# A change to a kernel

A Trainium2 kernel in raw Bass for eight cores. Each change is traced through the code before it is run; then its result is given, and at the end why.

## The inputs

From the reference program:

~~~python
D_MODEL = 1024
BATCH = 8
SEQ = 2048
DEPTH = 2
DEC_BATCH = 128
DEC_SEQ = 8
PAST_LEN = 16384
PAGE_SIZE = 128
MIX_WIDTH = D_MODEL
POOL_WIDTH = MIX_WIDTH // 2
CONV_WIDTH = MIX_WIDTH - POOL_WIDTH
POOL_WINDOWS = (2, 4, 8, 16)
N_POOL_GROUPS = len(POOL_WINDOWS)
POOL_GC = POOL_WIDTH // N_POOL_GROUPS
POOL_BUF = max(POOL_WINDOWS) - 1
CONV_K = 3
CONV_BUF = CONV_K - 1
N_CONV_HEADS = 8
D_FF = 4 * D_MODEL
PLE_DIM = 256
IN_COLS = POOL_WIDTH + 3 * CONV_WIDTH
EPS = 1e-6
kernel_name = "hybrid_pool_shortconv_decoder_step"
def setup_inputs(seed: int = 0) -> dict:
    key = jax.random.key(seed)
    ks = jax.random.split(key, 24)
    n = lambda k, s, sc=1.0: jax.random.normal(k, s, jnp.float32) * sc
    return {
        "x_prompt": n(ks[0], (BATCH, SEQ, D_MODEL)),
        "x_sample": n(ks[1], (DEC_BATCH, DEC_SEQ, D_MODEL)),
        "state_pool": n(ks[2], (DEPTH, DEC_BATCH, POOL_BUF, POOL_WIDTH)),
        "state_conv": n(ks[3], (DEPTH, DEC_BATCH, CONV_BUF, CONV_WIDTH)),
        "p_prompt": n(ks[4], (DEPTH, BATCH, SEQ, PLE_DIM)),
        "p_sample": n(ks[5], (DEPTH, DEC_BATCH, DEC_SEQ, PLE_DIM)),
        "norm_mix": 1.0 + n(ks[6], (DEPTH, D_MODEL), 0.05),
        "w_in": n(ks[7], (DEPTH, D_MODEL, IN_COLS), D_MODEL ** -0.5),
        "pool_w": n(ks[8], (DEPTH, N_POOL_GROUPS, POOL_GC, POOL_GC), POOL_GC ** -0.5),
        "pool_scale": 1.0 + n(ks[9], (DEPTH, POOL_WIDTH), 0.1),
        "conv_w": n(ks[10], (DEPTH, CONV_K, CONV_WIDTH), CONV_K ** -0.5),
        "conv_b": n(ks[11], (DEPTH, CONV_WIDTH), 0.02),
        "w_out": n(ks[12], (DEPTH, MIX_WIDTH, D_MODEL), MIX_WIDTH ** -0.5),
        "norm_mlp": 1.0 + n(ks[13], (DEPTH, D_MODEL), 0.05),
        "w_up": n(ks[14], (DEPTH, D_MODEL, D_FF), D_MODEL ** -0.5),
        "w_down": n(ks[15], (DEPTH, D_FF, D_MODEL), D_FF ** -0.5),
        "norm_ple": 1.0 + n(ks[16], (DEPTH, D_MODEL), 0.05),
        "w_ple_gate": n(ks[17], (DEPTH, D_MODEL, D_MODEL), D_MODEL ** -0.5),
        "w_ple_proj": n(ks[18], (DEPTH, PLE_DIM, D_MODEL), PLE_DIM ** -0.5),
        "norm_f": 1.0 + n(ks[19], (D_MODEL,), 0.05),
    }
~~~

## The kernel

This version passes the check below. Parts that the changes do not touch are left out, as marked.

~~~python
import numpy as np
from contextlib import ExitStack
import concourse.bass as bass
import concourse.mybir as mybir
from concourse.bass_utils import run_bass_kernel_spmd
F32 = mybir.dt.float32
BF16 = mybir.dt.bfloat16
AF = mybir.ActivationFunctionType
ALU = mybir.AluOpType
NCORES = 8
D = 1024
KT = 8
# ... lines 13 to 16 left out
DEPTH = 2
# ... lines 18 to 25 left out
TW = [512, 512, 512, 512, 128]
TOFF = [0, 512, 1024, 1536, 2048]
NTOK = SEQ + NS
NT = 5
SMP = 4
NSLOT = 9
# ... lines 32 to 38 left out
def by_tile():
    return [(c, t) for grp in ([0, SMP], [1], [2], [3]) for c in range(KT) for t in grp]
def by_column():
# ... lines 42 to 48 stand in the diff
COMPLETES = {2: (0, 0), 3: (0, 1), 4: (1, 0), 7: (1, 1)}
FIRST_PART = {2: 1, 7: 5, 3: 6}
WEIGHT_SUM_OF = {5: 1, 6: 2, 7: 3, 3: 4}
TOKEN_SUM_OF = {5: 1, 6: 2, 7: 3, 4: 4}
def mlp_groups(l):
    return [(kind, l, q, p, two) for p in range(2) for q in range(4) for kind in ("uprod", "prod") for two in TWOS]
def group_keys(group):
    kind, l, q, p, two = group
    products = [(kind, l, q, p, mp, i) for i in PRODUCTS for mp in two]
    sample = [({"uprod": "up", "prod": "down"}[kind], l, q, c, SMP) for c in range(2 * two[0], 2 * two[0] + 4)] if p == 0 else []
    return sample + products if group == mlp_groups(l)[0] else products + sample
def mlp_keys(l):
    return [key for group in mlp_groups(l) for key in group_keys(group)]
def group_of(key):
    kind, l, q, p, mp, i = key
    return kind, l, q, p, TWOS[mp // 2]
def neighbour(group, by):
# ... lines 66 to 71 stand in the diff
def gate_order(l):
    alone = lambda t: [(c, t) for c in range(KT)]
    woven = []
# ... lines 75 to 92 left out
def weight_blocks():
    out = []
    for l in range(DEPTH):
        for half in range(2):
            out += [("in", l, part * 2 + half) for part in (0, 2, 3, 1)]
        out += [("out", l, i) for i in range(4)]
        for n in range(8):
            out += [("up", l, n * 4 + i) for i in range(2)]
            out += [("sum", l, i) for i in range(2)] if n == 0 else []
            out += [("up", l, n * 4 + i) for i in range(2, 4)]
            out += [("down", l, n * 4 + i) for i in range(4)]
        out += [("ple", l, 0)] + [("gate", l, i) for i in range(4)]
    return out
BLOCKS = weight_blocks()
BLOCK_NO = {b: i for i, b in enumerate(BLOCKS)}
def block_of(key):
    kind, l = key[0], key[1]
# ... lines 110 to 112 left out
    if kind in ("up", "down"):
        return (kind, l, key[2] * 4 + key[3] // 2)
    if kind in ("uprod", "prod"):
        return ({"uprod": "up", "prod": "down"}[kind], l, key[3] * 16 + key[2] * 4 + key[4])
    if kind == "ple":
        return ("ple", l, 0)
    return (kind, l, key[2] // 2)
def gathers(nm):
    return nm[2] != SMP and nm[:2] != ("mix", 0) and nm != ("fin", DEPTH - 1, 3) and not (nm[0] == "ple" and nm[2] in (2, 3))
def reduced(nm):
    return nm[2] == SMP and nm[0] in ("mlp", "ple")
def bunched(nm):
    return nm in (("mix", 1, SMP), ("fin", DEPTH - 1, SMP))
class Plan:
    def __init__(self):
        self.now, self.later, self.n = 0.0, [], 0
        self.bank, self.prior, self.held = {}, {}, set()
# ... lines 130 to 132 left out
        self.at = None
        self.slot, self.loads, self.slot_user, self.free = {}, {}, [None] * NSLOT, [True] * NSLOT
        self.before_load = {}
        self.issued, self.limit = 4, 4
        self.sums, self.rooted, self.waiting = {}, {}, {}
        self.lay_out()
    def take_bank(self, key, hold=False):
# ... lines 140 to 148 left out
        if key[0] in ("in", "out", "up", "down", "gate", "ple"):
            self.slot_user[self.slot[block_of(key)]] = key
        return b
    def more(self, limit=None):
# ... lines 153 to 160 stand in the diff
                self.loads.setdefault(self.at, []).append(blk)
            self.issued += 1
    def done_with(self, *blks):
        for blk in blks:
            self.free[self.slot[blk]] = True
            self.more()
    def put(self, *step):
        self.steps.setdefault(self.at, []).append(step)
# ... lines 169 to 171 left out
    def advance(self, by):
        to = self.now + by
        while self.later:
            it = min(self.later, key=lambda z: z[:2])
            if it[0] > to:
                break
# ... lines 178 to 187 left out
    def unit(self, key, t, n=KT):
        self.at = key
        self.advance(n * (TW[t] / 2400.0 + 0.0025))
    def follow(self, nm, k, wait, lag, pace, gap=1.5, then=None, head=None, slow=0.0, late=0.3, behind=None):
# ... lines 192 to 260 left out
        self.at = "end"
        self.drain()
    def first_half(self):
# ... lines 264 to 267 left out
        def group(g, t, banks):
# ... lines 269 to 283 left out
        self.at = ("first", "lead", 1)
# ... lines 285 to 289 left out
        self.at = ("first", "end", 1)
# ... lines 291 to 297 left out
        group(1, 3, (4, 2, 6, 0))
        self.next_bank = 3
        self.at = ("in", 0, "b", 1, 3)
        self.done_with(*BLOCKS[0:4])
    def in_stage(self, l):
        if l == 0:
            self.first_half()
        for half in in_halves(l):
            for grp in in_groups(l):
                if half == 1 and grp == [2]:
                    self.folds(l)
                for g in (2 * half, 2 * half + 1):
# ... lines 310 to 316 left out
            self.done_with(*[block_of(("in", l, p, 2 * half, 0)) for p in PARTS])
    def folds(self, l):
        def one(i):
            for gp in range(2):
                self.take_bank(("fold", l, i, gp))
                self.put("fold", l, i, gp)
        for i in range(4):
            self.after(2.0 + 2.5 * i, lambda i=i: one(i))
    def out_stage(self, l):
        def sums():
            for n, (j, half) in enumerate([(j, half) for j in range(1, 5) for half in range(2)]):
                self.after(0.6 + 0.7 * n, lambda j=j, half=half: self.put("tokens", "uprod", l, 0, 0, j, half))
        for c, t in by_tile():
            key = ("out", l, c, t)
            self.take_bank(key)
# ... lines 332 to 344 stand in the diff
        self.oldest = True
        for k in range(KT):
            self.follow(("mlp", l, 2), k, 6.0 + 7.0 * k, 5.0, 5.0, gap=6.0, slow=3.0)
            self.follow(("mlp", l, 3), k, 64.0 + 7.0 * k, 5.0, 5.0, gap=6.0, slow=3.0)
        tokens = [(j, half) for j in range(1, 5) for half in range(2)]
        for key in keys:
            small = key[0] in ("up", "down")
            if small:
                self.take_bank(key)
                if key[:3] == ("down", l, 3):
                    self.follow(("ple", l, SMP), key[3], 2.0, 8.0, 5.0, gap=6.0, late=5.0)
            else:
                kind, _, q, p, mp, i = key
                chain = ({"uprod": "uchain", "prod": "chain"}[kind], l, q, p, mp, CHAIN[i])
                if i in (1, 5, 2):
                    self.open.add(self.take_bank(chain))
                self.slot_user[self.slot[block_of(key)]] = key
                if i in WEIGHT_SUM_OF:
# ... lines 363 to 370 stand in the diff
            if not small and i in (4, 3, 2):
                self.open.discard(self.bank[chain])
                self.closed[self.bank[chain]] = self.now
            if last[block_of(key)] == key:
                self.done_with(block_of(key))
            if key == ("down", l, 3, KT - 1, SMP):
                for k in range(KT):
                    self.follow(("ple", l, 0), k, 12.0 + 6.0 * k, 5.0, 5.0, gap=6.0, slow=3.0)
                    self.follow(("ple", l, 1), k, 66.0 + 6.0 * k, 5.0, 5.0, gap=6.0, slow=3.0)
# ... lines 380 to 387 stand in the diff
            joined = ("fin" if last else "mix", l if last else l + 1, 1) if t == SMP else None
            nm = ("fin", l, t) if last else ("mix", l + 1, t)
            self.take_bank(("gate", l, c, t))
            self.take_bank(("ple", l, c, t))
            if last:
                later = t == 3 and on_pool(c, t)
                pace = {SMP: 0.5, 1: 1.1, 2: 1.3, 3: 0.6}.get(t, 2.0)
                self.follow(nm, c, max(3.0, 10.7 - 0.86 * c) if t == 0 else 4.4 if later else 3.0, 3.5 if t == 3 else 4.5, pace, gap=1.0 if t == 3 else 1.5, then="store", head=joined)
            else:
                pace = 0.9 if t == SMP else 2.4 if t == 3 else 2.0
                self.follow(nm, c, max(3.0, 10.7 - 0.86 * c) if t == 0 else 3.0, 4.5, pace, gap=10.0 if t == 3 else 1.5, head=joined,
                            slow=3.0 if t == 3 else 0.0)
            self.unit(("gate", l, c, t), t, 10)
            if c % 2 and t == 3:
                self.done_with(("gate", l, c // 2))
                if c == KT - 1:
                    self.done_with(("ple", l, 0))
PLAN = Plan()
def norm_column(nm):
    return {"mix": V_NMIX + nm[1] * 8, "mlp": V_NMLP + nm[1] * 8, "ple": V_NPLE + nm[1] * 8, "fin": V_NF}[nm[0]]
class Signal:
    def __init__(self, nc, es, name, known, by=1):
        self.sem, self.name, self.by, self.n = es.enter_context(nc.semaphore(name)), name, by, 0
        self.known, self.seen = None if known is None else known[name], {}
    def up(self, key=None):
        self.n += self.by
        self.seen[key] = self.n
        return self.by
    def at(self, key):
        return 1 if self.known is None else self.known[key]
def program(known):
    nc = bass.Bass("TRN2", target_bir_lowering=False)
    dt_in = lambda name, shape: nc.dram_tensor(name, shape, F32, kind="ExternalInput").ap()
    dt_out = lambda name, shape: nc.dram_tensor(name, shape, F32, kind="ExternalOutput").ap()
# ... lines 422 to 434 left out
    y_p = dt_out("y_p", [4, 128, KT, 512])
    y_s = dt_out("y_s", [128, KT, NS])
    npp = dt_out("npp", [DEPTH, 128, 4, POOL_BUF])
# ... lines 438 to 443 stand in the diff
    with es:
        sb = lambda name, shape, dt: es.enter_context(nc.sbuf_tensor(name, shape, dt))
        h = [sb(f"h{t}", [128, KT, TW[t]], F32) for t in range(NT)]
        xn = [sb(f"xn{t}", [128, KT, TW[t]], BF16) for t in range(NT)]
        fm_all = sb("fm", [128, KT * NTOK], BF16)
        fm = [fm_all[:, KT * TOFF[t]:KT * (TOFF[t] + TW[t])].rearrange("p (k n) -> p k n", k=KT) for t in range(NT)]
        ring = sb("ring", [128, NSLOT, KT * 256], BF16)
# ... lines 451 to 475 left out
        TOKENS = {"uprod": {1: in_pE[:, 0:2048], 2: in_pE[:, 2048:4096], 4: in_arena[:, 0:2048]},
                  "prod": {1: spare[:, 0:2048], 2: spare[:, 2048:4096], 4: spare[:, 4096:6144]}}
        PART = [{1: af(1024, 512), 5: af(1536, 512), 6: spare[:, 6144:7168].bitcast(F32)},
# ... lines 479 to 484 left out
        first_sq += [fm[t][:, k, :] for t in (2, 3) for k in (2, 3)]
        made = []
        def signal(name, by=1):
            made.append(Signal(nc, es, name, known, by))
            return made[-1]
        full = signal("full")
        sq, root, cE, cCV, zf, part, relu, fsq, sig, fold, scaled = [signal(n) for n in ("sq", "root", "cE", "cCV", "zf", "part", "relu", "fsq", "sig", "fold", "scaled")]
        sqv, xnd, cvp, win, tap, hres, tsum, whole, fsv, wsv, prod, pws, summed = [signal(n) for n in ("sqv", "xnd", "cvp", "win", "tap", "hres", "tsum", "whole", "fsv", "wsv", "prod", "pws", "summed")]
        const, add, eh_in, eh_out, kE, kS, kCV, cvh, hpool, rooted, wsum = [signal(n) for n in ("const", "add", "eh_in", "eh_out", "kE", "kS", "kCV", "cvh", "hpool", "rooted", "wsum")]
# ... lines 494 to 499 stand in the diff
        vcol = lambda c: vec[:, c:c + 1]
        stored_before = {SMP: 0, 2: SMP, 3: 1}
        root_copy = {2: Z_T, 3: EH[:].rearrange("p a b -> p (a b)")[:, 0:512]}
        def wcol(blk, cc, k):
            o = (cc * KT + k) * 128 if blk[0] == "in" else k * 256 + cc * 128
# ... lines 505 to 514 stand in the diff
                blk = block_of((kind, l, q, p, mp, 1))
                s = slot_in[plan.slot[blk]]
                e.wait_ge(s.sem, s.at(blk))
# ... lines 518 to 533 stand in the diff
            if j == 3:
# ... lines 535 to 541 stand in the diff
            name, l, t = nm
            if name == "mlp":
                return hres, ("out", l, k, t)
            if name == "ple":
                return hres, ("down", l, 3, k, SMP) if t == SMP else completing("prod", l, 3, k, t)
            lg = l if name == "fin" else l - 1
            return (hpool, (lg, k, t)) if on_pool(k, t) else (hres, ("gate", lg, k, t))
        def read_by(key):
# ... lines 550 to 557 left out
            if kind in ("out", "down"):
                return hres, key
            if kind == "chain":
                return hres, ("prod",) + key[1:5] + ({"a": 4, "b": 3, "e": 2}[key[5]],)
            if kind == "uchain":
                _, l, q, p, mp, ch = key
                return (fsq, ("up", l, q, 2 * mp + 1, PAIRS[p][0])) if ch == "a" else (whole, ("uprod",) + key[1:5] + ({"b": 3, "e": 2}[ch],))
            if kind == "up":
                return fsq, key
            if kind == "gate":
                return sig, key
            if kind == "ple":
                _, l, c, t = key
                return (prod, (l, c, t)) if on_pool(c, t) else (hres, ("gate", l, c, t))
# ... lines 572 to 574 left out
        gathered = [("mlp", 0), ("ple", 0), ("mix", 1), ("mlp", 1), ("ple", 1), ("fin", 1)]
# ... lines 576 to 611 left out
        def tensor_program(e):
# ... lines 613 to 617 left out
            def weights_in(key, cc):
                blk = block_of(key)
                s = slot_in[plan.slot[blk]]
                e.wait_ge(s.sem, s.at(blk))
                if cc and BLOCK_NO[blk] < 4:
                    e.wait_ge(late_in[BLOCK_NO[blk]].sem, late_in[BLOCK_NO[blk]].at(blk))
            def product(key, cc, act, t, ready=None, n=KT):
                b, tw, blk = bank[key], TW[t], block_of(key)
# ... lines 626 to 630 left out
                mm.then_inc(full.sem, full.up(key))
# ... lines 632 to 635 left out
            def warm(i, n):
# ... lines 637 to 640 left out
                mm.then_inc(full.sem, full.up(key))
            def sum_squares(nm, q, first, last, k=None):
                b, tw = bank[("stat", nm)], TW[nm[2]]
                mm = e.matmul(ps[b][:, 0:tw], lhsT=ones[:], rhs=q[:, 0:tw], start=first, stop=last)
                mm.then_inc(full.sem, full.up(("stat", nm, k)))
            def behind(key):
                for step in steps.get(key, ()):
# ... lines 648 to 667 left out
                    elif step[0] == "fold":
                        _, l, i, gp = step
                        blk = ("out", l, i)
                        s = slot_in[plan.slot[blk]]
                        bank_free(step)
                        if gp == 0:
                            e.wait_ge(s.sem, s.at(blk))
# ... lines 675 to 679 left out
                        mm.then_inc(full.sem, full.up(step))
# ... lines 681 to 700 left out
            def lead(t, order):
                for i, k in order:
# ... lines 703 to 710 left out
                    if k == KT - 1:
                        mm.then_inc(full.sem, full.up(key))
            def share(key):
                kind, l, q, p, mp, i = key
                chain = ({"uprod": "uchain", "prod": "chain"}[kind], l, q, p, mp, CHAIN[i])
                group, blk, b = group_of(key), block_of(key), bank[chain]
# ... lines 717 to 720 left out
                else:
                    before = key[:5] + (IN_CHAIN_BEFORE[i],)
                    if kind == "prod":
                        e.wait_ge(hres.sem, hres.at(before))
                    elif i == 4:
                        e.wait_ge(whole.sem, whole.at(before))
# ... lines 727 to 730 left out
                if i in WEIGHT_SUM_OF:
                    s, at = weight_sum_ready(WEIGHT_SUM_OF[i], group, mp)
                    e.wait_ge(s.sem, s.at(at))
                if mp == 0 and (kind == "prod" or q == 0):
                    if i in TOKEN_SUM_OF:
                        e.wait_ge(tsum.sem, tsum.at((kind, l, q, p, TOKEN_SUM_OF[i], 1)))
# ... lines 737 to 743 stand in the diff
                    if i in WEIGHT_SUM_OF:
                        w = weight_sum(l, WEIGHT_SUM_OF[i], mp)[:, k * 128:k * 128 + 128]
                    else:
                        w = weight_part(blk, 1 if i == 4 else 0, 0 if i == 1 else 1)[:, k, :]
# ... lines 748 to 752 left out
                mm.then_inc(full.sem, full.up(key))
# ... lines 754 to 779 left out
            for l in range(DEPTH):
# ... lines 781 to 801 left out
                for key in mlp_keys(l):
                    if key[0] in ("uprod", "prod"):
                        share(key)
                    else:
# ... lines 806 to 808 left out
                        if key[0] == "down" and c == 0:
                            e.wait_ge(fsq.sem, fsq.at(("up", l, q, KT - 1, t)))
                        product(key, c % 2, xn if key[0] == "up" else fm, t, normed(("mlp", l, t)) if key[:4] == ("up", l, 0, 0) else None)
                    behind(key)
                for c, t in gate_order(l):
# ... lines 814 to 824 left out
                    mm.then_inc(full.sem, full.up(key2))
                    behind(key)
            behind("end")
        def scalar_program(e):
            def take_root(nms):
                for nm in nms:
                    b, tw = bank[("stat", nm)], TW[nm[2]]
                    e.wait_ge(full.sem, full.at(("stat", nm, KT - 1 if nm[:2] == ("mix", 0) else None)))
# ... lines 833 to 842 left out
            def behind(key):
                for step in steps.get(key, ()):
                    if step[0] == "sq":
# ... lines 846 to 852 left out
                        if not gathers(nm):
                            if k == 0 and nm[0] == "fin":
                                e.wait_ge(full.sem, full.at(("gate", DEPTH - 1, KT - 1, 0)))
# ... lines 856 to 868 left out
                    elif step[0] == "fold":
                        _, l, i, gp = step
                        e.wait_ge(full.sem, full.at(step))
                        e.activation(out=ring[:, plan.slot[("out", l, i)], gp * 512:gp * 512 + 512], in_=ps[bank[step]][:], func=AF.Copy).then_inc(fold.sem, fold.up(step))
            def first_squares(nm, ks):
# ... lines 874 to 878 left out
                for k in ks:
                    e.wait_ge(x_part(t, k).sem, 16)
                    n = 8 * t + k
                    if n >= 10:
                        m = n - 10
                        e.wait_ge(full.sem, full.at(("stat", ("mix", 0, m // 8), m % 8)))
                    e.activation(out=first_sq[n % 10], in_=h[t][:, k, :], func=AF.Square).then_inc(sq.sem, sq.up((nm, k)))
            def copy_u(x):
                l, g, t = x
                b, tw = bank[("in", l, "u", g, t)], TW[t]
                e.wait_ge(full.sem, full.at(("in", l, "u", g, t)))
                was = u_before(x)
                if was:
                    e.wait_ge(win.sem, win.at(was))
                    if was[2] == SMP:
                        e.wait_ge(eh_out.sem, eh_out.at(was))
                    else:
                        e.wait_ge(kE.sem, kE.at(was))
# ... lines 897 to 900 left out
            def copy_c(x):
                l, g, t = x
                b, tw = bank[("in", l, "c", g, t)], TW[t]
                e.wait_ge(full.sem, full.at(("in", l, "c", g, t)))
                was = c_before(x)
                if was:
                    e.wait_ge(tap.sem, tap.at(("y",) + was))
                    e.wait_ge(kCV.sem, kCV.at(was))
                    e.wait_ge(zf.sem, zf.at(was))
                if x == (1, 0, 0):
                    e.wait_ge(prod.sem, prod.at((0, 7, 3)))
# ... lines 912 to 916 left out
            def first_tap(x):
# ... lines 918 to 921 left out
                was = c_last(x)
                if was:
                    e.wait_ge(tap.sem, tap.at(("y",) + was))
# ... lines 925 to 966 left out
            for l in range(DEPTH):
# ... lines 968 to 981 left out
                def copy_part(key):
                    kind, _, q, p, mp, i = key
                    group = neighbour(group_of(key), -1)
                    while group and group[0] != "uprod":
                        group = neighbour(group, -1)
                    if group:
                        _, _, wq, wp, two = group
                        dm, dt = COMPLETES[{1: 2, 5: 7, 6: 3}[i]]
                        s, at = squared(l, wq, 2 * two[mp % 2] + dm, PAIRS[wp][dt])
                        e.wait_ge(s.sem, s.at(at))
                    elif (i, mp % 2) == (1, 0):
                        e.wait_ge(tap.sem, tap.at(("y",) + last_in(l)))
                        e.wait_ge(kCV.sem, kCV.at(last_in(l)))
                    elif (i, mp % 2) == (5, 1):
                        e.wait_ge(st_nps.sem, st_nps.at(l))
                    elif (i, mp % 2) == (6, 1) and l + 1 < DEPTH:
                        e.wait_ge(pws.sem, pws.at(l + 1))
                    e.wait_ge(full.sem, full.at(key))
                    e.activation(out=PART[mp % 2][i], in_=ps[bank[("uchain", l, q, p, mp, CHAIN[i])]][:], func=AF.Copy).then_inc(part.sem, part.up(key))
                def relu_squared(q, p, two, i):
                    dm, dt = COMPLETES[i]
                    t = PAIRS[p][dt]
                    for mp in two:
                        key = ("uprod", l, q, p, mp, i)
                        if i == 4:
                            e.wait_ge(full.sem, full.at(key))
                            x = ps[bank[("uchain", l, q, p, mp, "a")]][:]
                        else:
                            e.wait_ge(whole.sem, whole.at(key))
                            x = PART[mp % 2][FIRST_PART[i]]
                        e.activation(out=x, in_=x, func=AF.Relu).then_inc(relu.sem, relu.up(key))
                    for mp in two:
                        key = ("uprod", l, q, p, mp, i)
                        x = ps[bank[("uchain", l, q, p, mp, "a")]][:] if i == 4 else PART[mp % 2][FIRST_PART[i]]
                        e.wait_ge(relu.sem, relu.at(key))
                        e.activation(out=tokens_of("prod", p)[dt][:, 2 * mp + dm, :], in_=x, func=AF.Square).then_inc(fsq.sem, fsq.up(("up", l, q, 2 * mp + dm, t)))
                for key in mlp_keys(l):
                    if key[0] == "uprod":
# ... lines 1020 to 1027 stand in the diff
                        e.wait_ge(full.sem, full.at(key))
                        e.activation(out=x, in_=x, func=AF.Relu).then_inc(relu.sem, relu.up(key))
                        e.wait_ge(relu.sem, relu.at(key))
                        e.activation(out=fm[t][:, c, :], in_=x, func=AF.Square).then_inc(fsq.sem, fsq.up(key))
                    behind(key)
                for c, t in gate_order(l):
                    key = ("gate", l, c, t)
                    b, tw, i = bank[key], TW[t], g_turns[key]
                    e.wait_ge(full.sem, full.at(key))
                    if i >= 2:
                        e.wait_ge(prod.sem, prod.at(g_keys[i - 2][1:]))
# ... lines 1039 to 1044 left out
        def vector_program(e):
            def apply(nm, k):
# ... lines 1047 to 1057 left out
                e.scalar_tensor_tensor(out=dst, in0=h[t][:, k, :], scalar=vcol(norm_column(nm) + k), in1=ps[b][:, 0:tw],
                                       op0=ALU.mult, op1=ALU.mult).then_inc(xnd.sem, xnd.up((nm, k)))
            def behind(key):
                for step in steps.get(key, ()):
                    if step[0] == "apply" and not applied_on_pool(step[1], step[2]):
# ... lines 1063 to 1069 stand in the diff
                        e.wait_ge(sq.sem, sq.at((nm, KT - 2)))
                        e.tensor_reduce(out=ssum7, in_=sqs[:, 0:KT - 1, :].rearrange("p k n -> p n k"), axis=mybir.AxisListType.X, op=ALU.add).then_inc(summed.sem, summed.up())
                        e.wait_ge(sq.sem, sq.at((nm, KT - 1)))
                        e.wait_ge(summed.sem, summed.n)
                        e.tensor_tensor(out=ssum[:], in0=ssum7, in1=sqs[:, KT - 1, :], op=ALU.add).then_inc(summed.sem, summed.up(nm))
            def token_sums(kind, l, q, p, j, half):
                lo, hi = tokens_of(kind, p)
                k = 2 * half
                block = lambda x, lower: x[:, 4 * lower + k:4 * lower + k + 2, :].rearrange("p k n -> p (k n)")
                T = lambda j: token_sum(j, kind, p, k, 2)
                if kind == "uprod":
                    if (p, j, half) == (0, 1, 0):
                        e.wait_ge(kE.sem, kE.at((l, 3, 3)))
                        e.wait_ge(eh_out.sem, eh_out.at((l, 3, SMP)))
                        e.wait_ge(kS.sem, kS.at((l, 3, 2)))
                        e.wait_ge(kCV.sem, kCV.at(last_in(l)))
                    if (j, half) == (1, 0):
# ... lines 1087 to 1093 stand in the diff
                    e.wait_ge(tsum.sem, tsum.at((kind, l, q, p, j // 2, half)))
                a = block(lo, 1) if j == 4 else block(hi, 0 if j == 1 else 1)
                b = {1: block(lo, 0), 3: block(hi, 0)}[j] if j % 2 else T(j // 2)
                e.tensor_tensor(out=T(j), in0=a, in1=b, op=ALU.subtract).then_inc(tsum.sem, tsum.up((kind, l, q, p, j, half)))
            def product_cv(x):
# ... lines 1099 to 1101 left out
                e.wait_ge(full.sem, full.at(("in", l, "v", g, t)))
                if t == SMP:
                    c3 = cv_tok(CV_of(x))[:, :, CONV_BUF:CR]
                    e.tensor_tensor(out=c3, in0=c3, in1=rows(ps[b][:, 0:tw]), op=ALU.mult).then_inc(cvp.sem, cvp.up(x))
                else:
                    c2 = CV_of(x)[:, CONV_BUF:CONV_BUF + tw]
                    e.tensor_tensor(out=c2, in0=c2, in1=ps[b][:, 0:tw], op=ALU.mult).then_inc(cvp.sem, cvp.up(x))
            def windows(x):
# ... lines 1110 to 1114 left out
                if t == SMP:
                    tok = lambda T: e_tok(T)[:, :, POOL_BUF:ER]
                    prev, n, out = e_tok(E)[:, :, POOL_BUF - 1:ER - 1], NSEQ * ER, rows(fm[t][:, g, :])
                else:
                    tok = lambda T: T[:, HE:HE + tw]
                    prev, n, out = E[:, HE - 1:HE + tw - 1], HE + tw, fm[t][:, g, :]
# ... lines 1121 to 1145 left out
                e.scalar_tensor_tensor(out=out, in0=tok(src), scalar=1.0 / w, in1=tok(E), op0=ALU.mult, op1=ALU.subtract).then_inc(win.sem, win.up(x if t else None))
                if t == 0:
# ... lines 1148 to 1150 left out
                    e.tensor_tensor(out=src[:, HE:HE + w - 1], in0=src[:, HE:HE + w - 1], in1=invcnt[:, 0:w - 1], op=ALU.mult).then_inc(win.sem, win.up())
                    e.wait_ge(win.sem, win.n)
                    e.tensor_tensor(out=out[:, 0:w - 1], in0=src[:, HE:HE + w - 1], in1=E[:, HE:HE + w - 1], op=ALU.subtract).then_inc(win.sem, win.up(x))
            def rest_of_conv(x):
# ... lines 1155 to 1158 left out
                for o in (1, 0):
                    if o == 0:
                        e.wait_ge(tap.sem, tap.n)
                    e.scalar_tensor_tensor(out=Z_T[:, 0:m], in0=CV_of(x)[:, o:o + m], scalar=vcol(cw + 4 * o), in1=Z_T[:, 0:m],
                                           op0=ALU.mult, op1=ALU.add).then_inc(tap.sem, tap.up())
                b = bank[("in", l, "b", g, t)]
                e.wait_ge(full.sem, full.at(("in", l, "b", g, t)))
                e.wait_ge(tap.sem, tap.n)
                if t == SMP:
                    e.tensor_tensor(out=rows(fm[t][:, 4 + g, :]), in0=cv_tok(Z_T)[:, :, 0:DSEQ], in1=rows(ps[b][:, 0:TW[t]]), op=ALU.mult).then_inc(tap.sem, tap.up(("y",) + x))
                else:
                    e.tensor_tensor(out=fm[t][:, 4 + g, :], in0=Z_T[:, 0:TW[t]], in1=ps[b][:, 0:TW[t]], op=ALU.mult).then_inc(tap.sem, tap.up(("y",) + x))
            def scale_pool_w(l, src):
                e.wait_ge(pw_in.sem, pw_in.at(l))
                for g in range(4):
                    e.tensor_scalar(out=pwb[:, g, :], in0=src[:, g * 128:(g + 1) * 128], scalar1=vcol(V_PSC + l * 4 + g), scalar2=0.5 if g == 0 else 1.0,
                                    op0=ALU.mult, op1=ALU.mult).then_inc(pws.sem, pws.up(l))
# ... lines 1176 to 1178 left out
            def first_square(t, k):
                n = 8 * t + k
                e.wait_ge(x_part(t, k).sem, 16)
                if n >= 10:
                    m = n - 10
                    e.wait_ge(full.sem, full.at(("stat", ("mix", 0, m // 8), m % 8)))
                e.tensor_tensor(out=first_sq[n % 10], in0=h[t][:, k, :], in1=h[t][:, k, :], op=ALU.mult).then_inc(sqv.sem, sqv.up((("mix", 0, t), k)))
# ... lines 1186 to 1217 left out
            for l in range(DEPTH):
                for half in in_halves(l):
                    for grp in in_groups(l):
                        for g in (2 * half, 2 * half + 1):
# ... lines 1222 to 1230 left out
                def residual(key, c, t):
                    e.wait_ge(full.sem, full.at(key))
                    e.tensor_tensor(out=h[t][:, c, :], in0=h[t][:, c, :], in1=ps[bank[key]][:, 0:TW[t]], op=ALU.add).then_inc(hres.sem, hres.up(key))
# ... lines 1234 to 1236 left out
                def whole_part(key):
                    kind, _, q, p, mp, i = key
                    x = PART[mp % 2][FIRST_PART[i]]
                    e.wait_ge(part.sem, part.at(key[:5] + (FIRST_PART[i],)))
# ... lines 1241 to 1250 stand in the diff
                    if key[0] == "down":
                        residual(key, key[3], SMP)
                    elif key[0] == "up":
                        behind(key)
                    elif key[0] == "uprod":
# ... lines 1256 to 1269 stand in the diff
                        dm, dt = ADDED_TO[i]
# ... lines 1271 to 1278 stand in the diff
                    tw, b2 = TW[t], bank[("ple", l, c, t)]
                    G = G_T[g_turns[key] % 2][:, 0:tw]
                    e.wait_ge(sig.sem, sig.at(key))
                    e.wait_ge(full.sem, full.at(("ple", l, c, t)))
                    if on_pool(c, t):
# ... lines 1284 to 1286 left out
                        e.tensor_tensor(out=TMP_T[i % 2][:, 0:tw], in0=G, in1=ps[b2][:, 0:tw], op=ALU.mult).then_inc(prod.sem, prod.up((l, c, t)))
                    else:
                        e.tensor_tensor(out=ps[b2][:, 0:tw], in0=G, in1=ps[b2][:, 0:tw], op=ALU.mult).then_inc(prod.sem, prod.up((l, c, t)))
                        e.wait_ge(prod.sem, prod.n)
                        e.tensor_tensor(out=h[t][:, c, :], in0=h[t][:, c, :], in1=ps[b2][:, 0:tw], op=ALU.add).then_inc(hres.sem, hres.up(key))
                    behind(key)
            behind("end")
        def gpsimd_program(e):
            def load(blk):
                kind, l, i = blk
                s = plan.slot[blk]
                user = plan.before_load[blk]
                if user:
                    e.wait_ge(full.sem, full.at(user))
                if kind == "in":
                    dst, src = ring[:, s, :].rearrange("p (c n) -> p c n", c=2), w_in[l, i].rearrange("c p n -> p c n")
                else:
                    w = w_ple[l] if kind == "ple" else {"out": w_out, "up": w_up, "down": w_down, "gate": w_gate}[kind][l, i % 16]
                    dst, src = ring[:, s, :], w.rearrange("p a b -> p (a b)")
                e.dma_start(out=dst, in_=src).then_inc(slot_in[s].sem, slot_in[s].up(blk))
            def behind(key):
                for step in steps.get(key, ()):
                    if step[0] == "add" and step[2]:
# ... lines 1310 to 1316 left out
                        if k == KT - 1:
                            out = sqa[:, n % 2, :]
                            if n >= 2:
                                e.wait_ge(full.sem, full.at(("stat", gathered[n - 2], None)))
                        e.tensor_tensor(out=out, in0=acc, in1=sqf[:, square_place(nm, k), :], op=ALU.add).then_inc(add.sem, add.up((nm, k)))
                    elif step[0] == "apply" and applied_on_pool(step[1], step[2]):
                        nm, k = step[1], step[2]
                        t = nm[2]
                        s = st_y[2 * (t % 2) + k // 4]
                        e.wait_ge(root.sem, root.at(("copy", nm)))
# ... lines 1327 to 1333 stand in the diff
            def head_u(x):
                l, g, t = x
                was = u_before(x)
                if was:
                    e.wait_ge(win.sem, win.at(was))
                if l == 1 and u_at[x] - u_at[(1, 0, 0)] < 4:
                    e.wait_ge(full.sem, full.at(("ple", 0, 7, 3)))
# ... lines 1341 to 1344 left out
                elif t == 0:
# ... lines 1346 to 1359 left out
            def head_cv(x):
                l, g, t = x
                was = c_before(x)
                if was:
                    e.wait_ge(tap.sem, tap.at(("y",) + was))
                if x == (1, 0, 0):
                    e.wait_ge(prod.sem, prod.at((0, 7, 3)))
# ... lines 1367 to 1403 left out
            for cc in range(2):
                for i in range(4):
# ... lines 1406 to 1408 left out
                    e.dma_start(out=ring[:, i, o], in_=w_in[l, n, cc]).then_inc(s.sem, s.up(BLOCKS[i]))
# ... lines 1410 to 1417 left out
            for l in range(DEPTH):
# ... lines 1419 to 1434 left out
                for key in mlp_keys(l):
                    behind(key)
                    if key == ("uprod", l, 3, 1, 3, 4):
                        e.wait_ge(full.sem, full.at(key))
                        e.dma_start(out=pT, in_=p_in[l]).then_inc(p_load.sem, p_load.up(l))
                for c, t in gate_order(l):
                    key = ("gate", l, c, t)
                    if on_pool(c, t):
                        e.wait_ge(prod.sem, prod.at((l, c, t)))
# ... lines 1444 to 1446 left out
        def sync_program(e):
# ... lines 1448 to 1478 left out
            for l in range(DEPTH):
# ... lines 1480 to 1484 left out
                e.wait_ge(eh_out.sem, eh_out.at((l, 3, SMP)))
                e.dma_start(out=nps[l], in_=EH[:]).then_inc(st_nps.sem, st_nps.up(l))
                e.dma_start(out=ncs[l], in_=CVH[:, l]).then_inc(st_ncs.sem, st_ncs.up(l))
# ... lines 1488 to 1493 stand in the diff
                behind(("gate", DEPTH - 1, c, t))
            behind("end")
# ... lines 1496 to 1518 left out
def kernel(x_prompt, x_sample, state_pool, state_conv, p_prompt, p_sample,
# ... lines 1520 to 1523 left out
    if _NC is None:
# ... lines 1525 to 1563 left out
~~~

## The check

Each version is built for the chip and then run in the instruction-level simulator with its race detector on. The run must end, and the outputs must be finite and agree with the reference within bounds. A version can fail by a data race, a semaphore race, a deadlock, NaN or inf, wrong values, a read of memory that it has not written, or a refusal by the build. The simulator fills memory that was never written with NaN and refuses most reads of bytes that still belong to an earlier tile.

## Change 1, to the kernel above

~~~diff
--- before.py
+++ after.py
@@ -42,7 +42,7 @@
     return [(c, t) for c in range(KT) for t in range(NT)]
 PAIRS = ((0, 1), (2, 3))
 TWOS = ((0, 1), (2, 3))
-PRODUCTS = (1, 5, 6, 2, 7, 3, 4)
+PRODUCTS = (1, 5, 6, 3, 7, 2, 4)
 CHAIN = {1: "a", 6: "a", 7: "a", 4: "a", 5: "b", 3: "b", 2: "e"}
 IN_CHAIN_BEFORE = {6: 1, 7: 6, 4: 7, 3: 5}
 ADDED_TO = {1: (0, 0), 2: (0, 0), 6: (0, 1), 3: (0, 1), 4: (1, 0), 5: (1, 1), 7: (1, 1)}
@@ -66,6 +66,8 @@
     groups = mlp_groups(group[1])
     n = groups.index(group) + by
     return groups[n] if 0 <= n < len(groups) else None
+def sums_on_vector(group, j):
+    return j == 3 and group[0] == "uprod"
 def completing(kind, l, q, c, t):
     p, mp = t // 2, c // 2
     return (kind, l, q, p, mp, {v: i for i, v in COMPLETES.items()}[c % 2, t % 2])
@@ -153,8 +155,16 @@
         if limit is not None:
             self.limit = limit
         while self.issued < min(self.limit, len(BLOCKS)) and any(self.free):
+            blk = BLOCKS[self.issued]
             s = self.free.index(True)
-            blk = BLOCKS[self.issued]
+            if blk[0] == "sum" and blk[2] == 0:
+                pairs = [i for i in range(NSLOT - 1) if self.free[i] and self.free[i + 1]]
+                if not pairs:
+                    break
+                s = pairs[0]
+            elif blk[0] == "sum":
+                s = self.slot["sum", blk[1], 0] + 1
+                assert self.free[s]
             self.slot[blk], self.free[s] = s, False
             self.before_load[blk] = self.slot_user[s]
             if blk[0] != "sum":
@@ -332,13 +342,11 @@
             if t not in (2, 3):
                 self.follow(("mlp", l, t), c, 0.0, 5.0, 1.0, behind=sums if t == 1 else None)
             if (c, t) == (2, 2):
-                self.put_first("sums", mlp_groups(l)[0])
+                for j in range(1, 5):
+                    self.put("sums", mlp_groups(l)[0], j)
             self.unit(key, t)
             if t == 3 and c % 2:
                 self.done_with(block_of(key))
-    def put_first(self, name, group):
-        for j in range(1, 5):
-            self.put(name, group, j)
     def mlp_stage(self, l):
         keys = mlp_keys(l)
         last = {block_of(key): key for key in keys}
@@ -363,8 +371,9 @@
                     self.slot_user[self.slot[("sum", l, mp % 2)]] = key
             self.at = key
             if not small:
-                if mp % 2 and i in WEIGHT_SUM_OF and neighbour(group_of(key), 1):
-                    self.put("sums", neighbour(group_of(key), 1), WEIGHT_SUM_OF[i])
+                follower = neighbour(group_of(key), 1)
+                if mp % 2 and i in WEIGHT_SUM_OF and follower and follower[3] == 0:
+                    self.put("sums", follower, WEIGHT_SUM_OF[i])
                 if (kind, q, p) == ("prod", 3, 0) and mp % 2 and (mp == 3 or i == 4):
                     self.put("tokens", "uprod", l, 0, 1, *tokens.pop(0))
             self.unit(key, SMP if small else 0, KT if small else 4)
@@ -380,8 +389,8 @@
         self.done_with(("sum", l, 0), ("sum", l, 1))
         self.oldest = False
         for k in range(KT):
-            self.follow(("ple", l, 2), k, 0.3 + 1.0 * k, 5.0, 2.2)
-            self.follow(("ple", l, 3), k, 9.0 + 1.2 * k, 5.0, 2.2)
+            self.follow(("ple", l, 2), k, 0.5 + 1.4 * k, 5.0, 2.0)
+            self.follow(("ple", l, 3), k, 16.0 + 2.2 * k, 5.0, 1.5)
     def gate_stage(self, l):
         last = l == DEPTH - 1
         for c, t in gate_order(l):
@@ -438,6 +447,7 @@
     ncp = dt_out("ncp", [DEPTH, 128, 4, CONV_BUF])
     nps = dt_out("nps", [DEPTH, 128, 4, NSEQ * POOL_BUF])
     ncs = dt_out("ncs", [DEPTH, 128, 4, NSEQ * CONV_BUF])
+    kept_sums = nc.dram_tensor("kept_sums", [DEPTH, 16, 4, 128, 1024], BF16).ap()
     plan = PLAN
     bank, steps, loads = plan.bank, plan.steps, plan.loads
     es = ExitStack()
@@ -494,6 +504,8 @@
         slot_in = [signal(f"slot{i}", 16) for i in range(NSLOT)]
         late_in = [signal(f"late{i}", 16) for i in range(4)]
         x_in = [[signal(f"x{t}_{i}", 16) for i in range(n)] for t, n in enumerate((4, 4, 2, 2, 1))]
+        sum_out = [signal(f"sum_out{j}", 16) for j in range(1, 5)]
+        sum_in = [signal(f"sum_in{j}", 16) for j in range(1, 5)]
         vec_in, cvh_in, eh_load, pw_in, p_load = [signal(n, 16) for n in ("vec_in", "cvh_in", "eh_load", "pw_in", "p_load")]
         st_npp, st_ncp, st_nps, st_ncs = [signal(n, 16) for n in ("st_npp", "st_ncp", "st_nps", "st_ncs")]
         st_y = [signal(f"st_y{i}", 16) for i in range(4)]
@@ -505,10 +517,24 @@
             return ring[:, plan.slot[blk], o:o + 128]
         def weight_part(blk, cc, half):
             return ring[:, plan.slot[blk], :].rearrange("p (k c n) -> p k c n", k=KT, c=2)[:, 4 * half:4 * half + 4, cc, :]
-        def weight_sum(l, j, mp):
-            return ring[:, plan.slot[("sum", l, mp % 2)], (j - 1) * 512:j * 512]
+        def weight_sum(l, j, mp=None):
+            s = plan.slot["sum", l, 0]
+            both = ring[:, s:s + 2, :].rearrange("p a n -> p (a n)")[:, (j - 1) * 1024:j * 1024]
+            return both if mp is None else both[:, mp % 2 * 512:mp % 2 * 512 + 512]
         def weight_sum_ready(j, group, mp):
-            return (wsv, (group, mp, j)) if j == 3 else (wsum, (group, mp, j))
+            if group[3] == 1:
+                return sum_in[j - 1], group
+            return (wsv if sums_on_vector(group, j) else wsum), (group, mp, j)
+        def weight_sum_last_used(e, group, j, mps):
+            was = neighbour(group, -1)
+            if was is None:
+                e.wait_ge(full.sem, full.at(plan.before_load["sum", group[1], 0]))
+                e.wait_ge(full.sem, full.at(plan.before_load["sum", group[1], 1]))
+                return
+            for mp in mps:
+                e.wait_ge(full.sem, full.at(was[:4] + (was[4][mp % 2], {1: 5, 2: 6, 3: 7, 4: 3}[j])))
+            if was[3] == 0:
+                e.wait_ge(sum_out[j - 1].sem, sum_out[j - 1].at(was))
         def weight_sums(e, group, j):
             kind, l, q, p, two = group
             for mp in two:
@@ -518,16 +544,14 @@
                 square = lambda j: weight_sum(l, j, mp).rearrange("p (k n) -> p k n", k=4)
                 a11, a12, a21, a22 = [weight_part(blk, cc, half) for cc in range(2) for half in range(2)]
                 a, b, op = {1: (a21, a22, ALU.add), 2: (square(1), a11, ALU.subtract), 3: (a11, a21, ALU.subtract), 4: (a12, square(2), ALU.subtract)}[j]
-                was = neighbour(group, -1)
-                if was is None:
-                    user = plan.before_load[("sum", l, mp % 2)]
-                    e.wait_ge(full.sem, full.at(user))
-                else:
-                    e.wait_ge(full.sem, full.at(was[:4] + (was[4][mp % 2], {1: 5, 2: 6, 3: 7, 4: 3}[j])))
+                weight_sum_last_used(e, group, j, (mp,))
                 if j in (2, 4):
                     e.wait_ge(wsum.sem, wsum.at((group, mp, j // 2)))
                 done, at = weight_sum_ready(j, group, mp)
                 e.tensor_tensor(out=square(j), in0=a, in1=b, op=op).then_inc(done.sem, done.up(at))
+        def kept(group, j):
+            kind, l, q, p, two = group
+            return kept_sums[l, q * 4 + (kind == "prod") * 2 + two[0] // 2, j - 1]
         def tokens_of(kind, p):
             return [xn[t] for t in PAIRS[p]] if kind == "uprod" else [fm[0], fm[1]]
         def token_sum(j, kind, p, k, n=1):
@@ -535,7 +559,7 @@
                 return tokens_of(kind, p)[1][:, k:k + n, :].rearrange("p k n -> p (k n)")
             return TOKENS[kind][j][:, k * 512:k * 512 + n * 512]
         def squared(l, q, c, t):
-            return (fsv if t != SMP and (c % 2, t % 2) == (0, 1) else fsq), ("up", l, q, c, t)
+            return (fsv if t in (0, 2) and c in (0, 2) else fsq), ("up", l, q, c, t)
         def x_part(t, k):
             return x_in[t][k * len(x_in[t]) // KT]
         def norm_input(nm, k):
@@ -737,7 +761,7 @@
                     elif kind == "uprod":
                         e.wait_ge(xnd.sem, xnd.at((("mlp", l, PAIRS[p][1 if i == 3 else 0]), KT - 1)))
                     else:
-                        for c in {1: (3,), 2: (7,), 3: (6, 7)}[i]:
+                        for c in {1: (2, 3), 2: (6, 7), 3: (6, 7)}[i]:
                             s, at = squared(l, q, c, PAIRS[p][1 if i == 3 else 0])
                             e.wait_ge(s.sem, s.at(at))
                 for k in range(4):
@@ -1020,8 +1044,10 @@
                         _, _, q, p, mp, i = key
                         if i in (1, 5, 6):
                             copy_part(key)
-                        elif i in (2, 7, 4) and mp % 2:
+                        elif i in (3, 7, 4) and mp % 2:
                             relu_squared(q, p, TWOS[mp // 2], i)
+                        if (mp, i) == (3, 4):
+                            relu_squared(q, p, TWOS[1], 2)
                     elif key[0] == "up":
                         _, _, q, c, t = key
                         x = ps[bank[key]][:, 0:TW[t]]
@@ -1063,7 +1089,7 @@
                         apply(step[1], step[2])
                     elif step[0] == "tokens":
                         token_sums(*step[1:])
-                    elif step[0] == "sums" and step[2] == 3:
+                    elif step[0] == "sums" and sums_on_vector(step[1], step[2]):
                         weight_sums(e, *step[1:])
                     elif step[0] == "sum":
                         nm = step[1]
@@ -1087,7 +1113,7 @@
                         for t in PAIRS[p]:
                             e.wait_ge(xnd.sem, xnd.at((("mlp", l, t), KT - 1)))
                 else:
-                    for c, t in {1: ((k + 1, 0), (k, 1), (k + 1, 1)), 2: ((4 + k, 1), (5 + k, 1)), 3: (), 4: ((5 + k, 0),)}[j]:
+                    for c, t in {1: ((k, 0), (k + 1, 0), (k, 1), (k + 1, 1)), 2: ((4 + k, 1), (5 + k, 1)), 3: (), 4: ((4 + k, 0), (5 + k, 0))}[j]:
                         s, at = squared(l, q, c, PAIRS[p][t])
                         e.wait_ge(s.sem, s.at(at))
                 if j in (2, 4):
@@ -1241,10 +1267,10 @@
                     e.wait_ge(full.sem, full.at(key))
                     e.tensor_tensor(out=x, in0=x, in1=ps[bank[("uchain", l, q, p, mp, CHAIN[i])]][:], op=ALU.add).then_inc(whole.sem, whole.up(key))
                 def relu_squared(q, p, mp):
-                    t = PAIRS[p][1]
-                    x = PART[mp % 2][6]
-                    e.wait_ge(whole.sem, whole.at(("uprod", l, q, p, mp, 3)))
-                    e.scalar_tensor_tensor(out=fm[1][:, 2 * mp, :], in0=x, scalar=0.0, in1=x, op0=ALU.max, op1=ALU.mult).then_inc(fsv.sem, fsv.up(("up", l, q, 2 * mp, t)))
+                    t = PAIRS[p][0]
+                    x = PART[mp % 2][1]
+                    e.wait_ge(whole.sem, whole.at(("uprod", l, q, p, mp, 2)))
+                    e.scalar_tensor_tensor(out=fm[0][:, 2 * mp, :], in0=x, scalar=0.0, in1=x, op0=ALU.max, op1=ALU.mult).then_inc(fsv.sem, fsv.up(("up", l, q, 2 * mp, t)))
                 if l + 1 < DEPTH:
                     scale_pool_w(l + 1, Z_T)
                 for key in mlp_keys(l):
@@ -1256,14 +1282,12 @@
                         _, _, q, p, mp, i = key
                         if i in FIRST_PART:
                             whole_part(key)
-                        if i == 3 and mp % 2:
-                            relu_squared(q, p, mp - 1)
-                            relu_squared(q, p, mp)
-                            if mp == 3:
-                                for half in range(2):
-                                    token_sums("prod", l, q, p, 2, half)
-                        if (mp, i) in ((3, 2), (3, 7)):
-                            token_sums("prod", l, q, p, 1, 0 if i == 2 else 1)
+                        if (mp, i) == (1, 2):
+                            relu_squared(q, p, 0)
+                            relu_squared(q, p, 1)
+                        elif (mp, i) in ((3, 5), (3, 2)):
+                            for half in range(2):
+                                token_sums("prod", l, q, p, 1 if i == 5 else 2, half)
                         behind(key)
                     else:
                         _, _, q, p, mp, i = key
@@ -1271,8 +1295,10 @@
                         x = h[PAIRS[p][dt]][:, 2 * mp + dm, :]
                         e.wait_ge(full.sem, full.at(key))
                         e.tensor_tensor(out=x, in0=x, in1=ps[bank[("chain", l, q, p, mp, CHAIN[i])]][:], op=ALU.add).then_inc(hres.sem, hres.up(key))
-                        if mp < 2 and i in (6, 7):
-                            token_sums("prod", l, q, p, 3 if i == 6 else 4, mp)
+                        if (mp, i) in ((1, 5), (0, 6)):
+                            token_sums("prod", l, q, p, 3, 0 if i == 5 else 1)
+                        elif mp < 2 and i == 7:
+                            token_sums("prod", l, q, p, 4, mp)
                         behind(key)
                 for c, t in gate_order(l):
                     key = ("gate", l, c, t)
@@ -1327,7 +1353,7 @@
                         e.wait_ge(s.sem, s.at(stored_before[t]))
                         e.tensor_tensor(out=yt[t % 2][:, k, :], in0=h[t][:, k, :], in1=root_copy[t], op=ALU.mult).then_inc(rooted.sem, rooted.up((nm, k)))
                     elif step[0] == "sums":
-                        if step[2] != 3:
+                        if not sums_on_vector(step[1], step[2]):
                             weight_sums(e, *step[1:])
                 for blk in loads.get(key, ()):
                     load(blk)
@@ -1488,6 +1514,18 @@
                 if l + 1 < DEPTH:
                     e.wait_ge(tap.sem, tap.at(("y",) + last_in(l)))
                     e.dma_start(out=Z_T, in_=pool_w[l + 1].rearrange("p a b -> p (a b)")).then_inc(pw_in.sem, pw_in.up(l + 1))
+                for group in mlp_groups(l):
+                    for j in (1, 2, 4, 3):
+                        if group[3] == 0:
+                            for mp in group[4]:
+                                done, at = weight_sum_ready(j, group, mp)
+                                e.wait_ge(done.sem, done.at(at))
+                            e.dma_start(out=kept(group, j), in_=weight_sum(l, j)).then_inc(sum_out[j - 1].sem, sum_out[j - 1].up(group))
+                        else:
+                            weight_sum_last_used(e, group, j, group[4])
+                            e.wait_ge(sum_out[j - 1].sem, sum_out[j - 1].at(group[:3] + (0,) + group[4:]))
+                            e.dma_start(out=weight_sum(l, j), in_=kept(group, j)).then_inc(sum_in[j - 1].sem, sum_in[j - 1].up(group))
+                if l + 1 < DEPTH:
                     e.wait_ge(full.sem, full.at(("prod", l, 3, 1, 3, 4)))
                     e.dma_start(out=EH[:], in_=sp_in[l + 1]).then_inc(eh_load.sem, eh_load.up(l + 1))
             for c, t in gate_order(DEPTH - 1):
~~~

### Trace

1. The hunks, in order.
- `PRODUCTS` becomes 1,5,6,3,7,2,4. This reorders the chain banks a, b and e.
- `sums_on_vector` is new: only j=3 of `uprod` stays on the vector engine.
- `more` gives the two "sum" blocks adjacent ring slots.
- The out stage puts the first sums inline. Later "sums" steps exist only for followers with `follower[3] == 0` (p=0).
- The pacing of two `ple` follows changes.
- `kept_sums` is new in DRAM, with `sum_out` and `sum_in`, four semaphores each.
- `weight_sum` spans two slots, 1024 columns per j. `weight_sum_ready` and `weight_sum_last_used` follow it.
- `squared` moves `fsv` to t in (0,2), c in (0,2). The tensor waits, scalar `relu_squared`, vector `relu_squared` and the `token_sums` calls move to match.
- The sync engine gains a loop that stores sums in p=0 and loads them in p=1.

2. Product order in the chains. Chain b is 5 then 3, and a is 1,6,7,4. `IN_CHAIN_BEFORE` still gives 3:5. Does product 7 still find product 5 alone? `whole_part` for 7 uses `PART[..][5]`, copied after 5. Product 3 adding into b must follow that copy. For `prod` the line is `hres.at(before)`. For `uprod` it lies in lines 727 to 730, left out, but the dependency key (5) is unchanged. The algebra holds: 2 adds e to part 1, 3 adds b to part 6, 7 adds a to part 5. `e` is now opened after b closes, so fewer banks are open at once.

3. Who squares what? The vector engine at (mp 1, i 2) writes `fm[0]` channels 0 and 2 and raises `fsv`. The scalar engine runs i in (3,7,4) on each odd mp for every channel, and i=2 for `TWOS[1]` at (3,4), channels 4 and 6. Channels 0 and 2 of the low tile go to `fsv`, everything else to `fsq`. `squared` says exactly that. `copy_part` for i=1 looks up `COMPLETES[2]` = (0,0), so its reuse wait picks `fsv` after the first pair and `fsq` after the second.

4. Tensor raw-token waits, `{1: (2, 3), 2: (6, 7), 3: (6, 7)}`. Product 1 reads low channels 0..3: c=2 is the second `fsv`, c=3 the second `fsq` of i=4. Channels 0 and 1 precede them on their engines. Product 2 reads low 4..7: c=6 is the last of i=2, which runs after i=4. Product 3 reads high 4..7: c=6 from i=3, c=7 from i=7. All covered.

5. Token sums for `prod`.
- j=1 at (3,5) waits for low and high k, k+1: all squared by the first pair's products 2, 3, 4 and 7.
- j=2 at (3,2) waits for high 4+k, 5+k. These need the scalar engine at (3,3) and (3,7), which need `whole` of 3 and 7, issued earlier on the vector engine. No cycle.
- j=3 runs at (1,5) half 0 and (0,6) half 1. It overwrites high channels 0..3 in place; j=1 has read them and no product uses them raw. Its inputs were waited for at j=1 and j=2.
- j=4 at (0,7) and (1,7) now waits for both low channels.

Product 7 asks for sum 3 half 1 and product 4 for sum 4 half 1, and both are made before. Can the next q's squares overwrite `fm` too soon? They follow a `full` of a later product, and that product follows products that waited on these sums.

6. The slot pair. Can the pair search fail, so that gpsimd waits for a product that lies after its own step? For l=0, assuming the slots fill in order (the limit is set in unseen lines), in0..3 sit in 0..3, in4..7 in 4..7, out0 in 8. The first four freed give out1..3 and up0. Of the second four, the first freed takes up1. Three of slots 4..7 remain, which always contain a pair.

For l=1, the 64 MLP blocks cycle through the seven remaining slots. With sums at 5,6 the cycle is 3,4,7,8,0,1,2. Block 64 (`ple`) lands in 4, gates in 7,8,0,1, the next in-blocks in 2,3,5,6, and then in4..7 in 7,8,0,1. The first freed of these takes up1. Whatever the order, (7,8) or (0,1) remains. So `before_load` names in-products, before the out stage. The `assert self.free[s]` holds.

7. Does each slot's `slot_user` still cover its readers, now that slot s holds j=1,2 and s+1 holds j=3,4 for both mp? The even-mp user ends as (mp 2, i 7), after (mp 3, i 6), the last reader of j=2. The odd user is (mp 3, i 7), the last reader of j=3. Product 3 comes earlier. Tensor matmuls complete in program order, by the Trainium skill's TensorE page, so the load that follows is safe. In the other direction, a first group waits for both `before_load` entries.

8. Shapes. `ring[:, s:s+2, :]` flattens to 4096 columns; j=4 takes 3072:4096. `kept` gives [128,1024] bf16; its index q*4+2+1 reaches 15 of 16. Plain HWDGE copies, same dtype. The new elementwise op reads SBUF only, which is legal on gpsimd.

9. p=0 order. For group 0, gpsimd writes j=1,2,4 and vector j=3. Sync waits for `done` of both mp, then stores j in the order 1,2,4,3. For group 1, j=1 waits for `full` of product 5 and `sum_out[0].at(was)`. So the store has finished reading before the overwrite.

Is one semaphore ever shared by two stores in flight? The DMA page warns against that. Store n+1 needs sums that waited for store n, so there is only one. `wsum` is raised by gpsimd alone and `wsv` by vector alone, although j=3 of `prod` moves to gpsimd.

10. p=1, first group (uprod,0,1,(0,1)). `was` is (prod,3,0,(2,3)); sync waits for its products 5,6,3,7 in its own j order 1,2,4,3, the tensor order, and for `sum_out` of `was` and of the same group at p=0. Might a load overwrite S2 while gpsimd still reads it for S4? Sync had already waited for `wsum` of S4 before storing that group. Last trip, (prod,3,1,(2,3)): it waits for `full` of the previous pair, whose products had waited for `sum_in`, so again one load in flight. Tensor waits on `sum_in[j - 1], group`.

11. Sync as a blocker. EH loading follows the loop, and its old wait, the last `uprod`/`prod` completion, comes after the loop's last wait anyway. `st_nps` and `pw_in` are raised by DMAs issued before the loop. Vector at (1,7) waits for sum store 3 of the current group; its sums are complete before product 7 runs. No cycle.

12. Re-paced `ple` follows. They delay norms of tiles 2 and 3, with the last square step of tile 3 starting near 31 µs. Each gate unit lasts about 2.2 µs, so tiles 0 and 1 would take about 35 µs if they come first. `gate_order` is partly left out, so this is a residual risk only.

13. Weighing. No fault was found. The riskiest new access is the p=1 load over ring sums that had been stored and read in p=0. `weight_sum_last_used` closes it, together with the wait on `sum_out` of the p=0 group. What remains is planner timing in unseen lines, and a hang there would be the likeliest failure. The forecast is a pass.

Verdict before the run: it passes the check (chance of passing: 82 in 100).

### Result

The version failed with a data race.

~~~text
RaceCondition: Single-core race (core 0)
READ(h1) without proper synchronization with prior op WRITE(h1) which is DVE instruction #289, but this READ is only synchronized with DVE instructions through #286.
Prior Instruction I-14457 : DVE TensorTensor out=[dt.float32@h1_set:[[4096, 128], [1, 512]]] in=[dt.float32@h1_set:[[4096, 128], [1, 512]], dt.float32@ps1_set:[[512, 128], [1, 512]]] op=AluOpType.add  update:S[hres]++1
Current Instruction I-14462 : DVE TensorTensor out=[dt.float32@h1_set:[[4096, 128], [1, 512]]] in=[dt.float32@h1_set:[[4096, 128], [1, 512]], dt.float32@ps3_set:[[512, 128], [1, 512]]] op=AluOpType.add  update:S[hres]++1
~~~

## Trying a fix

Vector instruction #289 adds product 6 to `h1`; the current add, product 3, also goes there, since `ADDED_TO` gives both (0, 1). It is known to follow vector work only through #286. Recounted for mp 0 and 1: adds of product 5 are #286 and #287, a `token_sums` call is #288, the add of (0, 6) is #289. The vector engine waits only for `full` of product 3, before which the tensor engine waited for `hres` of product 5, by `IN_CHAIN_BEFORE`. Formerly product 7, which waits for 6, stood between; the new `PRODUCTS` puts 3 directly after 6. Product 3 therefore needs a wait for `hres` of 6. On the vector engine this leaves the tensor stream unheld. The other pairs, 1 with 2 and 5 with 7, remain covered by product 7's wait.

~~~diff
--- before.py
+++ after.py
@@ -1294,4 +1294,6 @@
                         dm, dt = ADDED_TO[i]
                         x = h[PAIRS[p][dt]][:, 2 * mp + dm, :]
+                        if i == 3:
+                            e.wait_ge(hres.sem, hres.at(key[:5] + (6,)))
                         e.wait_ge(full.sem, full.at(key))
                         e.tensor_tensor(out=x, in0=x, in1=ps[bank[("chain", l, q, p, mp, CHAIN[i])]][:], op=ALU.add).then_inc(hres.sem, hres.up(key))
~~~

The new wait names the add of product 6 for the same mp, issued earlier on the same engine, so it orders the two accesses to `h` and cannot deadlock. Every `prod` group and both layers take this line. The race appeared in the first such group, so the stored and reloaded sums of p=1, the second layer and the re-paced `ple` norms may still hide a fault. The recount found none there, but left-out lines keep the odds moderate. Chance of passing: 72 in 100.

The patched version passed the check.

The run confirms that one wait, for `hres` of product 6 before the add of product 3, closes the reported race, and that no second fault lay behind it in the simulator; the patched version was not run on a chip. It cures the fault and keeps all of the change. It gives up only the freedom to issue that add before the earlier one has completed. The printed lines show no other place to mend.

## Why change 1 failed

Program order on the vector engine does not order a read after a write: the later add needs an explicit drain before it or a wait that implies the earlier add, its own or one passed on through another engine. The Trainium skill's VectorE page says likewise that the DRAIN does not make a same-engine read-after-write safe. Before the change the tensor engine's `hres.at(before)` for product 7 passed it on.

Chip: not run. The page measured that one intervening vector instruction removed staleness in its cases, and at least one stands here; whether that always suffices is unclear.

The trace in hindsight. Step 2 stopped too early, at a line that is true: "For `prod` the line is `hres.at(before)`." It checked that chain b's bank was read before product 3 added into it, and assumed that this covered everything 3 touches. The destination in `h` was never visited: no step ran `ADDED_TO` through the new order.

The printed code showed it. `x = h[PAIRS[p][dt]][:, 2 * mp + dm, :]` names the slice that an add both reads and writes, and the only wait printed before the add is on `full`.

For `uprod` the destination is covered, because `whole_part` waits for `part.at(key[:5] + (FIRST_PART[i],))`, which names 6 for 3. Step 12's worry about pacing did not show in the patched version. Step 13 misplaced the risk: it named the p=1 load and a planner hang, and the fault was in neither.

To carry over. When a change reorders products that accumulate into a shared destination, list each pair of adds to one slice and find the wait between them, even on one vector queue; a wait may have come only from another product's place in the tensor order.
